# A change to a kernel

A Trainium2 kernel in raw Bass. Each change is traced through the code before it is run; then its result is given, and at the end why.

## The inputs

From the reference program:

~~~python
D_MODEL = 1024
BATCH = 1
SEQ = 1024
DEPTH = 1
CHUNK = 64
N_MEM = 256
EPS = 1e-6
NEG = -1e30
A_HEADS = 8
A_KV_HEADS = 2
A_HEAD_DIM = 64
A_WINDOW = 128
A_WIN_CHUNKS = A_WINDOW // CHUNK
A_WIDTH = A_HEADS * A_HEAD_DIM
B_HEADS = 4
B_QK_DIM = 64
B_V_DIM = 2 * B_QK_DIM
B_WIDTH = B_HEADS * B_V_DIM
B_QBLOCK = 128
M_HEADS = 4
M_HEAD_DIM = 128
M_WIDTH = M_HEADS * M_HEAD_DIM
MIX_WIDTH = A_WIDTH + B_WIDTH + M_WIDTH
IN_SIZES = [
    A_WIDTH,
    A_KV_HEADS * A_HEAD_DIM,
    A_KV_HEADS * A_HEAD_DIM,
    A_WIDTH,
    2 * B_HEADS * B_QK_DIM,
    2 * B_HEADS * B_QK_DIM,
    B_WIDTH,
    B_WIDTH,
    M_WIDTH,
    M_WIDTH,
]
IN_COLS = int(sum(IN_SIZES))
IN_SPLITS = [int(v) for v in np.cumsum(IN_SIZES)[:-1]]
kernel_name = "hybrid_swa_sink_diffattn_memxattn_block"
_drawn_inputs = setup_inputs
def setup_inputs(seed: int = 0) -> dict:
    key = jax.random.key(seed)
    ks = jax.random.split(key, 16)
    f32 = jnp.float32
    x = jax.random.normal(ks[0], (BATCH, SEQ, D_MODEL), f32)
    mem = jax.random.normal(ks[1], (BATCH, N_MEM, D_MODEL), f32)
    w_in = jax.random.normal(ks[2], (DEPTH, D_MODEL, IN_COLS), f32) * D_MODEL ** -0.5
    g_norm = 1.0 + 0.02 * jax.random.normal(ks[3], (DEPTH, D_MODEL), f32)
    a_sinks = 0.5 * jax.random.normal(ks[4], (DEPTH, A_HEADS), f32)
    b_lambda_q1 = 0.1 * jax.random.normal(ks[5], (DEPTH, B_QK_DIM), f32)
    b_lambda_k1 = 0.1 * jax.random.normal(ks[6], (DEPTH, B_QK_DIM), f32)
    b_lambda_q2 = 0.1 * jax.random.normal(ks[7], (DEPTH, B_QK_DIM), f32)
    b_lambda_k2 = 0.1 * jax.random.normal(ks[8], (DEPTH, B_QK_DIM), f32)
    b_subln_g = 1.0 + 0.02 * jax.random.normal(ks[9], (DEPTH, B_V_DIM), f32)
    g_mem = 1.0 + 0.02 * jax.random.normal(ks[10], (DEPTH, D_MODEL), f32)
    w_mem_kv = jax.random.normal(ks[11], (DEPTH, D_MODEL, 2 * M_WIDTH), f32) * D_MODEL ** -0.5
    w_out = jax.random.normal(ks[12], (DEPTH, MIX_WIDTH, D_MODEL), f32) * MIX_WIDTH ** -0.5
    g_final = 1.0 + 0.02 * jax.random.normal(ks[13], (D_MODEL,), f32)
    return {"x": x, "mem": mem, "w_in": w_in, "g_norm": g_norm, "a_sinks": a_sinks,
            "b_lambda_q1": b_lambda_q1, "b_lambda_k1": b_lambda_k1,
            "b_lambda_q2": b_lambda_q2, "b_lambda_k2": b_lambda_k2,
            "b_subln_g": b_subln_g, "g_mem": g_mem, "w_mem_kv": w_mem_kv,
            "w_out": w_out, "g_final": g_final}
def setup_inputs(seed=0):
    import zlib
    import numpy as np
    out = dict(_drawn_inputs(seed))
    spreads = {}
    factors = {'g_norm': 5.28,
     'a_sinks': 8.0,
     'b_lambda_q1': 8.0,
     'b_lambda_q2': 3.511,
     'b_lambda_k2': 5.393,
     'b_subln_g': 8.0,
     'g_mem': 8.0,
     'g_final': 2.741}
    for name, (base, spread) in spreads.items():
        noise = np.random.default_rng([zlib.crc32(name.encode()), seed]).standard_normal(out[name].shape)
        drawn = base * np.exp(spread * noise) if base else spread * noise
        out[name] = __import__('jax').numpy.asarray(drawn.astype(out[name].dtype))
    for name, factor in factors.items():
        out[name] = (out[name] * factor).astype(out[name].dtype)
    return out
~~~

## The kernel

This version passes the check below. Parts that the changes do not touch are left out, as marked.

~~~python
import concourse.bass as bass
from concourse import mybir
from contextlib import ExitStack
from math import prod
F32 = mybir.dt.float32
F32R = mybir.dt.float32r
ALU = mybir.AluOpType
ACT = mybir.ActivationFunctionType
AX = mybir.AxisListType
P = 128
SEQ, D, MEM = 1024, 1024, 256
KT = D // P
ST = SEQ // P
HALF = 512
EPS = 1e-6
CHUNK = 64
HEADS = 4
DK = 64
AQ, AK, AV, AG, BQ, BK, BV, BG, MQ, MG = 0, 512, 640, 768, 1280, 1792, 2304, 2816, 3328, 3840
MIX_TILES = 12
POOL_WO = 2
LAM_INIT = 0.8 - 0.6
QK_SCALE = DK ** -0.5
# ... lines 24 to 32 left out
BETWEEN = {
# ... lines 34 to 36 left out
    (2, 1, 3): [("b_spread", 0, 0)],
# ... lines 38 to 40 left out
    (3, 1, 2): [("b_spread", 1, 0), ("b_scores", 4, 0), ("b_spread", 1, 1), ("b_mix", 0, 0)],
# ... lines 42 to 44 left out
    (4, 1, 2): [("b_mix", 1, 1), ("b_spread", 2, 0), ("b_spread", 2, 1)],
    (4, 1, 3): [("b_scores", 6, 0), ("b_spread", 2, 2), ("b_mix", 2, 0), ("b_mix", 2, 1), ("b_scores", 6, 1)],
# ... lines 47 to 51 left out
    (6, 0, 0): [("b_spread", 3, 0), ("b_spread", 3, 1), ("a_scores", 2), ("a_mix", 0), ("a_spread", 1), ("m_scores", 0), ("a_norm", 2)],
    (6, 0, 1): [("b_spread", 3, 2)],
    (6, 0, 2): [("b_mix", 3, 0), ("m_norm", 0)],
    (6, 0, 3): [("b_spread", 3, 3), ("b_mix", 3, 1)],
# ... lines 56 to 78 left out
HEAD = head_steps()
# ... lines 80 to 98 left out
T_AT = numbered(*[s for s in HEAD if s[0] in ("v_spread", "b_spread", "m_spread", "a_spread", "b_squares")])
T_SPLIT = numbered(*[s for s in HEAD if s[0] in ("v_spread", "b_spread", "m_spread")])
PT_AT = numbered(*[s for s in HEAD if s[0] in ("b_spread", "m_spread", "b_squares")])
PT_MIX = numbered(*[s for s in HEAD if s[0] in ("b_spread", "m_spread")])
assert list(PT_MIX) == [(s[0][0] + "_spread",) + s[1:] for s in HEAD if s[0] in ("b_mix", "m_mix")]
# ... lines 104 to 108 left out
NMIX = len(PT_MIX)
def build(nc, x, mem, w_in, g_norm, a_sinks, lq1, lk1, lq2, lk2, subln_g, g_mem, w_mem_kv, w_out,
          g_final, y):
    mixed = nc.dram_tensor("mixed", (MIX_TILES * P, SEQ), F32).ap()
# ... lines 113 to 120 left out
    begins = {}
    def sb(name, shape, dt=F32):
        begins[name] = place[0]
        t = nc.alloc_sbuf_tensor_at(name, shape, dt, offset=place[0])
        place[0] += (prod(shape[1:]) * 4 + 31) // 32 * 32
        return t
    def sb_over(name, shape, begin, end, dt=F32):
        assert begin + prod(shape[1:]) * 4 <= end, (name, begin, end)
        return nc.alloc_sbuf_tensor_at(name, shape, dt, offset=begin)
    ctx = ExitStack()
    with ctx:
        def sem(name):
            return ctx.enter_context(nc.semaphore(name))
        w_raw = sb("w_raw", [P, 2, KT * P])
        w_hi = sb("w_hi", [P, 2, KT * P], F32R)
        w_lo = sb("w_lo", [P, 2, KT * P], F32R)
        gates = {g: sb(f"gate_{g}", [P, SEQ]) for g in "abm"}
        ident = sb("ident", [P, P])
        ones = sb("ones", [P, P], F32R)
        small = sb("small", [P, 64])
        eps = small[:, 0:1]
        neg_lam = small[:, 1:2]
        subln = small[:, 2:3]
        lam_sums = small[:, 4:6]
        lam_exps = small[:, 6:8]
        ssq = small[:, 8:10]
        std = small[:, 10:12]
        rstd = small[:, 12:14]
        mean_sq = small[:, 40:42]
        newton = small[:, 42:44]
        newton_by = small[:, 44:46]
        rstd_fine = small[:, 46:48]
        y_ssq = small[:, 48:52]
        sink_in = small[:, 16:24]
        sinks = small[:, 24:40]
        stats_b = sb("stats_b", [P, 32])
        b_max = stats_b[:, 0:4]
        b_neg = stats_b[:, 4:8]
        b_sum = stats_b[:, 8:12]
        b_inv = stats_b[:, 12:16]
        stats_m = sb("stats_m", [P, 8])
        m_max, m_neg, m_sum, m_inv = (stats_m[:, 2 * n:2 * n + 2] for n in range(4))
        stats_a = sb("stats_a", [P, 32])
# ... lines 164 to 170 stand in the diff
        x_lo = sb("x_lo", [P, KT, SEQ], F32R)
        logits = sb("logits", [P, 2, 2, SEQ])
        p_hi = sb("p_hi", [P, PT_RING, HALF], F32R)
        p_lo = sb("p_lo", [P, PT_RING, HALF], F32R)
        mk_raw = sb("mk_raw", [P, HEADS, MEM])
        mv_raw = sb("mv_raw", [P, HEADS, 2, P])
        mk_hi = sb("mk_hi", [P, MEM], F32R)
        mk_lo = sb("mk_lo", [P, MEM], F32R)
        mv_hi = sb("mv_hi", [P, 2, P], F32R)
        mv_lo = sb("mv_lo", [P, 2, P], F32R)
        m_probs = sb("m_probs", [P, 2, MEM])
        a_q = sb("a_q", [P, SEQ])
        a_k = sb("a_k", [P, CHUNK + SEQ])
        a_v = sb("a_v", [P, 2 * ST, P])
        a_band = sb("a_band", [P, 4, P])
        a_probs = sb("a_probs", [P, 4, P])
        a_pt = sb("a_pt", [P, 4, P])
        b_out = sb("b_out", [P, CHUNK + SEQ])
        b_bias = sb("b_bias", [P, SEQ + P])
        a_bias = sb("a_bias", [P, 2, 2, P])
        main_end = place[0]
        q_m_hi, q_m_lo = q_b[:, 0, :], q_b[:, 1, :]
        bv_t = b_out[:, 0:SEQ]
        squares = logits[:, 0, 0, :]
        inv_rms = logits[:, 0, 1, :]
        mem_hi = q_b[:, :, :].rearrange("p a n -> p (a n)").rearrange("p (k n) -> p k n", k=KT)
        mem_lo = k_b[:, :, :].rearrange("p a n -> p (a n)").rearrange("p (k n) -> p k n", k=KT)
        mem_raw = [sb_over(f"mem_raw{n}", [P, D], begins["p_hi"] + n * D * 4, begins["mk_raw"]) for n in range(2)]
        rows_raw = [logits[:, 0, 0, :], logits[:, 0, 1, :]]
        rows = [logits[:, 1, 0, :], logits[:, 1, 1, :]]
        g_norm_b, g_mem_b, mv_t = gates["a"], gates["b"], gates["m"]
        av_t = b_out
        lam_in = a_pt[:, :, 0:DK]
        lam_prod = a_band[:, 0:2, 0:DK]
        WO = 2 * D * 4
        wo_begins = [begins["k_b"], begins["q_b"], begins["k_lo"]]
        wo_begins += [begins["x_hi"] + n * WO for n in range(2 * KT * SEQ * 4 // WO)]
        wo = [sb_over(f"wo{j + 1}", [P, 2, D], b, b + WO, F32R)
              for j, b in enumerate(wo_begins[:MIX_TILES - 1])]
        wo_raw = [sb_over(f"wo_raw{j + 1}", [P, D], b + D * 4, b + WO)
                  for j, b in enumerate(wo_begins[:MIX_TILES - 1])]
        MIX = MIX_TILES * P * 4
# ... lines 213 to 219 stand in the diff
                  for n in range(2)]
        rows_begin = begins["mk_hi"]
        x_res = sb_over("x_res", [P, 2, D], rows_begin, begins["b_out"])
        y_row = sb_over("y_row", [P, 2, D], rows_begin + 2 * D * 4, begins["b_out"])
        y_sq = sb_over("y_sq", [P, D], rows_begin + 4 * D * 4, begins["b_out"])
        g_fin = sb_over("g_fin", [P, D], rows_begin + 5 * D * 4, begins["b_out"])
        assert main_end <= nc.sbuf_usable_end, main_end
        acc = ctx.enter_context(nc.psum_tensor("acc", [P, 2, HALF], F32))
        score = ctx.enter_context(nc.psum_tensor("score", [P, S_RING, HALF], F32))
        trans = ctx.enter_context(nc.psum_tensor("trans", [P, T_RING, HALF], F32))
        mixo = ctx.enter_context(nc.psum_tensor("mixo", [P, HALF], F32))
        y_acc = [score[:, 0, :], score[:, 1, :], trans[:, 0, :], trans[:, 1, :]]
        raw_full = [sem("raw_full0"), sem("raw_full1")]
        w_hi_done = sem("w_hi_done")
        w_lo_done = sem("w_lo_done")
        mem_full = [sem("mem_full0"), sem("mem_full1")]
        rows_full = [sem("rows_full0"), sem("rows_full1")]
        consts_full = sem("consts_full")
        gmem_full = sem("gmem_full")
        gnorm_full = sem("gnorm_full")
        rows_std = sem("rows_std")
        rows_sq = sem("rows_sq")
        mean_made = sem("mean_made")
        rows_inv = sem("rows_inv")
        rows_done = sem("rows_done")
        acc_full = sem("acc_full")
# ... lines 246 to 253 left out
        pt_done = sem("pt_done")
# ... lines 255 to 257 left out
        a_mixed = sem("a_mixed")
        o_free = sem("o_free")
        bias_made = sem("bias_made")
        b_neg_made = sem("b_neg_made")
        b_exp = sem("b_exp")
        b_inv_made = sem("b_inv_made")
        b_scaled = sem("b_scaled")
        b_ready = sem("b_ready")
        m_max_made = sem("m_max_made")
        m_neg_made = sem("m_neg_made")
        m_inv_made = sem("m_inv_made")
        m_ready = sem("m_ready")
        mkv_hi = sem("mkv_hi")
        mkv_lo = sem("mkv_lo")
        a_max_made = sem("a_max_made")
        a_top_made = sem("a_top_made")
        a_neg_made = sem("a_neg_made")
        a_off_made = sem("a_off_made")
        a_exp_made = sem("a_exp_made")
        a_den_made = sem("a_den_made")
        a_inv_made = sem("a_inv_made")
        a_ready = sem("a_ready")
        rms_made = sem("rms_made")
        inv_made = sem("inv_made")
        b_normed = sem("b_normed")
        b_gated = sem("b_gated")
        spilled = {g: sem(f"spilled_{g}") for g in "abm"}
        mask_made = sem("mask_made")
        const_made = sem("const_made")
        table_step = sem("table_step")
        lam_exp = sem("lam_exp")
        mix_full = [sem("mix_full0"), sem("mix_full1")]
        mix_last = [sem("mix_last0"), sem("mix_last1")]
        wo_full = [sem(f"wo_full{j}") for j in range(1, MIX_TILES)]
        wo_hi_done = sem("wo_hi_done")
        wo_lo_first = sem("wo_lo_first")
        wo_lo_done = sem("wo_lo_done")
        mix_lo_mid = sem("mix_lo_mid")
        mix_hi_done = sem("mix_hi_done")
        mix_lo_done = sem("mix_lo_done")
        y_full = sem("y_full")
        res_full = [sem("res_full0"), sem("res_full1")]
        gfin_full = sem("gfin_full")
        y_added = [sem("y_added0"), sem("y_added1")]
        y_sqd = sem("y_sqd")
        y_sum = sem("y_sum")
        y_std = sem("y_std")
        y_inv = sem("y_inv")
        y_done = sem("y_done")
        stored = [sem("stored0"), sem("stored1")]
        block = ctx.enter_context(nc.Block())
        def at(number, h, per_turn, before=0):
            return h * per_turn + (before + number + 1)
        def raw_at(w, h):
            return h * (NT // 2 * 32) + 32 * ((PRE_TILES + w) // 2 + 1)
        @block.sync
        def _(sp):
            def load_tile(view, slot, cols, split):
                dst = w_raw[:, slot, :].rearrange("p (k n) -> p k n", k=KT)
                if split is not None:
                    for c in range(2):
                        sp.dma_start(dst[:, :, c * DK:(c + 1) * DK], view[:, :, bass.ds(cols + c * split, DK)])\
# ... lines 320 to 347 left out
            for w in range(2):
                sp.wait_ge(w_lo_done, PRE_TILES - 1 + w)
                load_tile(w_in_v, w, TILES[w][1], 4 * DK)
            def load_head_tile(w, h):
                name, col, two = TILES[w % NT]
                step = DK if two else P
                sp.wait_ge(w_lo_done, at(w - 2, h, NT, PRE_TILES))
                load_tile(w_in_v, w % 2, h * step + (col + (step if w >= NT else 0)), 4 * DK if two else None)
# ... lines 356 to 362 left out
            with sp.Fori(0, HEADS - 1) as h:
# ... lines 364 to 367 left out
            for w in range(2, NT):
                load_head_tile(w, HEADS - 1)
            n_tiles = PRE_TILES + NT * HEADS
            def load_wo(j):
                t, g = divmod(j, 3)
                first = (t * DK, (512 + t * P), (1024 + t * P))[g]
                second = first + (4 * DK if g == 0 else DK)
                dst = wo_raw[j - 1] if j else w_raw[:, 0, :]
                for c, row in enumerate((first, second)):
                    sp.dma_start(dst[c * DK:(c + 1) * DK, :], w_out_v[row:row + DK, :])\
# ... lines 378 to 383 left out
            H = HEADS - 1
# ... lines 385 to 388 left out
            sp.wait_ge(mkv_lo, 2 * HEADS)
# ... lines 390 to 392 left out
            sp.wait_ge(s_free_dve, len(S_BY_DVE) * HEADS)
            load_mix(1, 1, 0)
            sp.wait_ge(s_full, NS * HEADS)
            load_wo(2)
            sp.wait_ge(pt_done, at(PT_MIX[("b_spread", 3, 3)], H, NMIX))
            load_wo(3)
            sp.wait_ge(acc_full, PRE_ACC + 2 * NT * HEADS)
# ... lines 400 to 405 left out
            for g in "mab":
                sp.wait_ge(spilled[g], 16 * HEADS)
            load_mix(0, 0, 1)
            load_mix(1, 1, 1)
            for j in range(10, MIX_TILES):
                load_wo(j)
            sp.wait_ge(t_free, PRE_T + NTB * HEADS)
            sp.wait_ge(pt_done, NMIX * HEADS)
            sp.wait_ge(a_mixed, 4 * HEADS)
# ... lines 415 to 441 left out
        def _(act):
# ... lines 443 to 461 left out
            act.wait_ge(const_made, 1)
# ... lines 463 to 472 left out
            def prologue_step(q, par, more=True):
# ... lines 474 to 480 left out
                for u in range(2):
                    act.wait_ge(t_full, q * 4 + (5 + 2 * par + u))
                    act.activation(x_hi[:, 4 * u:4 * u + 4, bass.ds(q * 2 * P + par * P, P)],
# ... lines 484 to 494 left out
            with act.Fori(0, HEADS) as h:
                def start():
                    act.wait_ge(t_free, 22)
                    act.wait_ge(s_full, h * NS)
                    act.wait_ge(pt_done, h * NMIX)
# ... lines 500 to 509 left out
                def evacuate(w, s):
# ... lines 511 to 515 left out
                    if name == "bk":
                        for c in range(2):
                            for half in range(2):
                                act.activation(k_b[half * DK:(half + 1) * DK, c, cols],
                                               acc[c * DK:(c + 1) * DK, s, :], ACT.Copy).then_inc(acc_part, 1)
                    elif name == "bq":
                        for c in range(2):
                            act.activation(q_b[c * DK:(c + 1) * DK, c, cols], acc[c * DK:(c + 1) * DK, s, :],
                                           ACT.Copy, scale=QK_SCALE).then_inc(acc_part, 1)
                    elif name == "mq":
                        act.wait_ge(s_full, at(S_AT[("b", 7, 1, 1)], h, NS))
                        act.activation(q_m_hi[:, cols], acc[:, s, :], ACT.Copy).then_inc(acc_part, 1)
                    else:
                        g = name[0]
                        act.wait_ge(spilled[g], h * 16)
                        act.activation(gates[g][:, cols], acc[:, s, :], ACT.Tanh, scale=0.5).then_inc(acc_part, 1)
# ... lines 532 to 545 left out
                def v_spread(half):
                    if half == 0:
                        act.wait_ge(pt_done, h * NMIX)
                    take_hi(("v_spread", half), v_hi[:, 4 * half:4 * half + 4, :].rearrange("p j n -> p (j n)"))
                def p_slot_free(n):
                    if n < PT_RING:
                        act.wait_ge(pt_done, h * NMIX)
# ... lines 553 to 555 left out
                    if last in PT_MIX:
                        act.wait_ge(pt_done, at(PT_MIX[last], h, NMIX))
# ... lines 558 to 589 left out
                    act.activation(inv_rms[:, cols], inv_rms[:, cols], ACT.Sqrt).then_inc(rms_made, 1)
                for s in HEAD:
                    if s[0] == "start":
                        start()
                    elif s[0] == "weights":
                        weights(s[1])
                    elif s[0] == "evacuate":
                        evacuate(*s[1:])
                    elif s[0] == "b_scores":
                        b_scores(*s[1:])
                    elif s[0] in ("b_spread", "m_spread"):
                        p_spread(s)
                    elif s[0] == "v_spread":
                        v_spread(s[1])
                    elif s[0] == "m_norm":
                        m_norm(s[1])
                    elif s[0] == "a_scores":
                        a_scores(s[1])
                    elif s[0] == "b_squares":
                        b_squares(s[1])
                    elif s[0] == "b_finish":
                        b_finish(s[1])
            def mix_hi_part(par, js, arrived, full):
                act.wait_ge(arrived[par], full)
                act.activation(mix_hi[par][:, js, :], mix_raw[par][:, js, :], ACT.Copy).then_inc(mix_hi_done, 1)
# ... lines 615 to 620 stand in the diff
            wo_hi_part(1)
            wo_hi_part(2)
            mix_hi_part(0, slice(3, 9), mix_full, 16)
            mix_hi_part(1, slice(3, 9), mix_full, 16)
            for j in range(3, 7):
                wo_hi_part(j)
            mix_hi_part(0, slice(9, 12), mix_last, 16)
            mix_hi_part(1, slice(9, 12), mix_last, 16)
            for j in range(7, MIX_TILES):
                wo_hi_part(j)
            def finish_row(par, z):
                for s in range(2):
                    cols = slice(s * HALF, (s + 1) * HALF)
                    act.wait_ge(y_added[par], z * 2 + (s + 1))
                    act.activation(y_sq[:, cols], y_row[:, par, cols], ACT.Square,
                                   accum_out=y_ssq[:, 2 * par + s:2 * par + s + 1]).then_inc(y_sqd, 1)
                act.wait_ge(y_sum, z * 2 + (par + 1))
                act.activation(std[:, par:par + 1], ssq[:, par:par + 1], ACT.Sqrt, bias=eps, scale=1.0 / D)\
                   .then_inc(y_std, 1)
            with act.Fori(0, ST // 2 - 1) as z:
                for par in range(2):
                    act.wait_ge(y_full, z * 4 + 2 * (par + 1))
                    mix_hi_part(par, slice(0, 9), mix_full, z * 16 + 32)
                    mix_hi_part(par, slice(9, 12), mix_last, z * 16 + 32)
                    finish_row(par, z)
            for par in range(2):
                finish_row(par, ST // 2 - 1)
        @block.gpsimd
        def _(pool):
            pool.memset(eps, EPS).then_inc(const_made, 1)
            pool.memset(ident[:, :], 0.0).then_inc(mask_made, 1)
            pool.wait_ge(mask_made, 1)
            pool.affine_select(out=ident[:, :], in_=ident[:, :], compare_op=ALU.not_equal, fill=1.0,
                               base=0, pattern=[[-1, P]], channel_multiplier=1).then_inc(const_made, 1)
            pool.memset(a_k[:, 0:CHUNK], 0.0).then_inc(const_made, 1)
            pool.iota(b_bias[:, :], [[1, SEQ + P]], base=-(SEQ - P), channel_multiplier=-1,
                      allow_small_or_imprecise_dtypes=True).then_inc(const_made, 1)
            pool.iota(a_bias[:, :, :, :], [[0, 4], [1, P]], base=-CHUNK, channel_multiplier=-1,
                      allow_small_or_imprecise_dtypes=True).then_inc(const_made, 1)
            def split_lo(slot, n):
                for s in range(2):
                    cols = slice(s * HALF, (s + 1) * HALF)
                    pool.wait_ge(w_hi_done, n + (s + 1))
                    last = pool.tensor_tensor(w_lo[:, slot, cols], w_raw[:, slot, cols],
# ... lines 665 to 670 stand in the diff
                    split_lo(1 - par, q * 4 + 2 * (1 + par))
            split_lo(1, 2 * 9)
            split_lo(0, 2 * 10)
            with pool.Fori(0, HEADS) as h:
                def start():
                    pool.wait_ge(mkv_hi, h * 2 + 2)
                    pool.tensor_tensor(mk_lo[:, :], mk_raw[:, bass.ds(h, 1), :].rearrange("p a n -> p (a n)"),
                                       mk_hi[:, :].bitcast(F32), ALU.subtract).then_inc(mkv_lo, 1)
                    pool.tensor_tensor(mv_lo[:, :, :].rearrange("p a n -> p (a n)"),
                                       mv_raw[:, bass.ds(h, 1), :, :].rearrange("p h a n -> p (h a n)"),
                                       mv_hi[:, :, :].rearrange("p a n -> p (a n)").bitcast(F32), ALU.subtract)\
                        .then_inc(mkv_lo, 1)
                def b_combine(i):
                    width = sum(n for _, n in b_pieces(i))
                    pool.wait_ge(b_inv_made, at(i, h, ST))
                    pool.nop(nofuse=True)
                    pool.tensor_scalar(logits[:, i % 2, 1, 0:width], logits[:, i % 2, 1, 0:width],
                                       b_inv[:, 2 * (i % 2) + 1:2 * (i % 2) + 2], neg_lam, ALU.mult, ALU.mult)\
                        .then_inc(b_scaled, 1)
                def m_norm(m):
                    pool.wait_ge(m_inv_made, at(m, h, 4))
                    pool.tensor_tensor(m_probs[:, :, :], m_probs[:, :, :],
                                       m_inv.rearrange("p (a n) -> p a n", n=1).broadcast_to([P, 2, MEM]), ALU.mult)\
                        .then_inc(m_ready, 1)
                def a_norm(m):
                    pool.wait_ge(a_inv_made, at(m, h, 4))
# ... lines 697 to 703 left out
                def b_squares(s):
# ... lines 705 to 707 left out
                    pool.wait_ge(t_full, at(T_AT[("b_spread", 3, 3)], h, NTB, PRE_T))
# ... lines 709 to 725 left out
                    elif s[0] == "b_squares":
                        b_squares(s[1])
            def mix_lo_part(par, js, n):
                pool.wait_ge(mix_hi_done, n + 1)
                pool.tensor_tensor(mix_lo[par][:, js, :], mix_raw[par][:, js, :], mix_hi[par][:, js, :].bitcast(F32),
                                   ALU.subtract).then_inc(mix_lo_done, 1)
            pool.wait_ge(pt_done, NMIX * HEADS)
            pool.wait_ge(t_full, PRE_T + NTB * HEADS)
            for par in range(2):
                mix_lo_part(par, slice(0, 3), par)
            for j in range(1, POOL_WO + 1):
                pool.wait_ge(wo_hi_done, j)
                pool.tensor_tensor(wo[j - 1][:, 1, :], wo_raw[j - 1][:, :], wo[j - 1][:, 0, :].bitcast(F32),
                                   ALU.subtract).then_inc(wo_lo_first, 1)
            mix_lo_part(1, slice(3, 9), 3)
            for par in range(2):
                mix_lo_part(par, slice(9, 12), 4 + par)
            with pool.Fori(0, ST // 2 - 1) as z:
                for par in range(2):
                    for p, js in enumerate((slice(0, 9), slice(9, 12))):
                        mix_lo_part(par, js, z * 4 + (6 + 2 * par + p))
        @block.vector
        def _(dve):
            steps = [0]
            def table(ins):
                steps[0] += 1
                ins.then_inc(table_step, 1)
                dve.wait_ge(table_step, steps[0])
            dve.wait_ge(gmem_full, 16)
            def normalise(raw, par, gain, r):
                one = slice(par, par + 1)
                dve.wait_ge(rows_sq, r + 1)
                dve.tensor_scalar(mean_sq[:, one], ssq[:, one], 1.0 / D, EPS, ALU.mult, ALU.add)\
                   .then_inc(mean_made, 1)
                dve.wait_ge(rows_std, r + 1)
                dve.reciprocal(rstd[:, one], std[:, one]).then_inc(rows_inv, 1)
                dve.wait_ge(mean_made, r + 1)
                dve.wait_ge(rows_inv, r * 4 + 1)
                dve.scalar_tensor_tensor(out=newton[:, one], in0=mean_sq[:, one], scalar=rstd[:, one],
                                         in1=rstd[:, one], op0=ALU.mult, op1=ALU.mult).then_inc(rows_inv, 1)
                dve.wait_ge(rows_inv, r * 4 + 2)
                dve.tensor_scalar(newton_by[:, one], newton[:, one], -0.5, 1.5, ALU.mult, ALU.add)\
                   .then_inc(rows_inv, 1)
                dve.wait_ge(rows_inv, r * 4 + 3)
                dve.tensor_tensor(rstd_fine[:, one], rstd[:, one], newton_by[:, one], ALU.mult).then_inc(rows_inv, 1)
                dve.wait_ge(rows_inv, r * 4 + 4)
                dve.scalar_tensor_tensor(out=rows[par], in0=raw[par][:, 0:D], scalar=rstd_fine[:, one],
                                         in1=gain[:, :], op0=ALU.mult, op1=ALU.mult).then_inc(rows_done, 1)
            for par in range(2):
                normalise(mem_raw, par, g_mem_b, par)
            for par in range(2):
                for u in range(2):
                    dve.wait_ge(t_hi, 2 * par + u + 1)
                    out = slice(4 * u, 4 * u + 4), slice(par * P, (par + 1) * P)
                    dve.tensor_tensor(mem_lo[:, out[0], out[1]], trans[:, u, :].rearrange("p (k n) -> p k n", k=4),
                                      mem_hi[:, out[0], out[1]].bitcast(F32), ALU.subtract).then_inc(t_free, 1)
            dve.wait_ge(gnorm_full, 16)
            normalise(rows_raw, 0, g_norm_b, 2)
            def prologue_step(q, par, more=True):
# ... lines 785 to 787 left out
                dve.tensor_copy(out, acc[:, par, 0:MEM]).then_inc(acc_free, 1)
                if more:
                    normalise(rows_raw, 1 - par, g_norm_b, q * 2 + (3 + par))
                for u in range(2):
                    dve.wait_ge(t_hi, q * 4 + (5 + 2 * par + u))
                    cols = bass.ds(q * 2 * P + par * P, P)
                    dve.tensor_tensor(x_lo[:, 4 * u:4 * u + 4, cols],
                                      trans[:, u, :].rearrange("p (k n) -> p k n", k=4),
                                      x_hi[:, 4 * u:4 * u + 4, cols].bitcast(F32), ALU.subtract)\
# ... lines 797 to 808 left out
            for s in range(2):
                dve.wait_ge(acc_full, 9 + s)
                dve.tensor_copy(av_t[:, CHUNK + s * HALF:CHUNK + (s + 1) * HALF], acc[:, s, :]).then_inc(acc_free, 1)
# ... lines 812 to 821 left out
            dve.wait_ge(const_made, 5)
# ... lines 823 to 826 left out
            masks = [b_bias[0:CHUNK, SEQ - P + CHUNK:SEQ + P], b_bias[CHUNK:P, SEQ:SEQ + P],
# ... lines 828 to 830 left out
            for s in range(2):
                dve.wait_ge(acc_full, 11 + s)
                dve.tensor_copy(a_k[:, CHUNK + s * HALF:CHUNK + (s + 1) * HALF], acc[:, s, :]).then_inc(acc_free, 1)
            for v in range(4):
                dve.wait_ge(t_full, 23 + v)
                dve.tensor_copy(a_v[:, 4 * v:4 * v + 4, :].rearrange("p c n -> p (c n)"), trans[:, v % 2, :])\
                   .then_inc(t_free, 1)
            with dve.Fori(0, HEADS) as h:
                def start():
                    dve.wait_ge(s_free_dve, h * len(S_BY_DVE))
                    dve.tensor_scalar(b_bias[:, :], b_bias[:, :], 0.25, None, ALU.mult).then_inc(bias_made, 1)
                    dve.tensor_scalar(a_bias[:, :, :, :], a_bias[:, :, :, :], 0.5, None, ALU.mult)\
                       .then_inc(bias_made, 1)
                    dve.wait_ge(bias_made, h * 2 + 2)
                parts = {"bk": 4, "bq": 2, "bv": 0, "aq": 0, "ag": 1, "mq": 1, "mg": 1, "bg": 1}
                per_turn = 2 * sum(parts.values())
                before = {}
                n = 0
                for w, (name, _, _) in enumerate(TILES):
                    for s in range(2):
                        n += parts[name]
                        before[(w, s)] = n
                def evacuate(w, s):
                    name = TILES[w][0]
                    cols = slice(s * HALF, (s + 1) * HALF)
                    if name == "bv":
                        dve.wait_ge(b_gated, h * 2)
                    if parts[name]:
                        dve.wait_ge(acc_part, h * per_turn + before[(w, s)])
                    else:
                        dve.wait_ge(acc_full, at(2 * w + s, h, 2 * NT, PRE_ACC))
# ... lines 862 to 868 stand in the diff
                            ps = slice(c * DK, (c + 1) * DK)
                            po = slice((1 - c) * DK, (2 - c) * DK)
                            last = dve.scalar_tensor_tensor(out=q_b[po, c, cols], in0=acc[ps, s, :], scalar=QK_SCALE,
                                                            in1=q_b[ps, c, cols].bitcast(F32), op0=ALU.mult,
                                                            op1=ALU.subtract)
                    elif name == "bv":
                        last = dve.tensor_copy(bv_t[:, cols], acc[:, s, :])
                    elif name == "aq":
                        last = dve.tensor_scalar(a_q[:, cols], acc[:, s, :], QK_SCALE, None, ALU.mult)
                    elif name == "mq":
                        last = dve.tensor_tensor(q_m_lo[:, cols], acc[:, s, :], q_m_hi[:, cols].bitcast(F32),
                                                 ALU.subtract)
                    else:
                        g = gates[name[0]]
                        last = dve.scalar_tensor_tensor(out=g[:, cols], in0=g[:, cols], scalar=1.0,
                                                        in1=acc[:, s, :], op0=ALU.add, op1=ALU.mult)
                    last.then_inc(acc_free, 1)
                def b_scores(i, p):
                    if p == 0 and i >= 2:
                        g = i // 2 - 1
                        dve.wait_ge(t_full, at(T_AT[("b_spread", g, g)], h, NTB, PRE_T))
                    elif p == 0:
                        dve.wait_ge(t_full, h * NTB + PRE_T)
                        dve.wait_ge(b_normed, h * 2)
                    if p == 0 and i >= 1:
                        dve.wait_ge(b_neg_made, at(i - 1, h, ST))
                    pieces = b_pieces(i)
                    a, n = pieces[p]
                    for c in range(2):
# ... lines 898 to 900 left out
                        rel = SEQ - P - i * P + a
# ... lines 902 to 926 left out
                def gate(g, m):
# ... lines 928 to 930 left out
                    else:
                        dve.wait_ge(pt_done, at(PT_MIX[("m_spread", m)], h, NMIX))
# ... lines 933 to 937 left out
                def b_take(g):
                    if g == 0:
                        dve.wait_ge(t_full, at(T_AT[("v_spread", 1)], h, NTB, PRE_T))
                    dve.wait_ge(pt_done, at(PT_MIX[("b_spread", g, g)], h, NMIX))
# ... lines 942 to 953 left out
                def a_scores(m):
                    dve.wait_ge(a_ready, at(m - 1, h, 4) if m else h * 4)
                    for g in range(2):
# ... lines 957 to 959 left out
                        for c in range(2):
                            ps = slice(c * CHUNK, (c + 1) * CHUNK)
                            bias = a_bias[ps, g, 0:2, :] if m == 0 else \
                                a_bias[ps, g, 1:2, :].broadcast_to([CHUNK, 2, P])
                            last = dve.tensor_tensor(a_band[ps, 2 * g:2 * g + 2, :], s[ps, :, c * CHUNK:c * CHUNK + P],
# ... lines 965 to 1007 left out
                for s in HEAD:
# ... lines 1009 to 1016 left out
                    elif s[0] == "v_spread":
                        half = s[1]
                        take_lo(s, v_lo[:, 4 * half:4 * half + 4, :].rearrange("p j n -> p (j n)"),
                                v_hi[:, 4 * half:4 * half + 4, :].rearrange("p j n -> p (j n)"))
                    elif s[0] in ("b_spread", "m_spread"):
# ... lines 1022 to 1045 left out
            dve.wait_ge(pt_done, NMIX * HEADS)
            dve.wait_ge(t_full, PRE_T + NTB * HEADS)
            dve.tensor_tensor(mix_lo[0][:, 3:9, :], mix_raw[0][:, 3:9, :], mix_hi[0][:, 3:9, :].bitcast(F32),
                              ALU.subtract).then_inc(mix_lo_mid, 1)
            for j in range(POOL_WO + 1, MIX_TILES):
# ... lines 1051 to 1077 left out
        def _(pe):
# ... lines 1079 to 1090 left out
            pe.wait_ge(const_made, 2)
# ... lines 1092 to 1102 left out
            with pe.Fori(0, 4) as q:
                for par in range(2):
                    pe.wait_ge(w_lo_done, q * 2 + (par + 1))
                    pe.wait_ge(acc_free, q * 2)
                    for k in range(KT):
                        w = slice(k * P, (k + 1) * P)
                        last = product(acc[:, par, 0:MEM], w_hi[:, par, w], w_lo[:, par, w], mem_hi[:, k, :],
                                       mem_lo[:, k, :], k == 0, k == KT - 1)
                    last.then_inc(acc_full, 1)
                    pe.wait_ge(rows_done, q * 2 + (par + 3))
                    for u in range(2):
                        pe.wait_ge(t_free, q * 4 + (2 * par + u + 3))
                        spread_rows(par, u)
            def project(w, s, k):
                tile = slice(k * P, (k + 1) * P)
                cols = slice(s * HALF, (s + 1) * HALF)
                return product(acc[:, s, :], w_hi[:, w % 2, tile], w_lo[:, w % 2, tile], x_hi[:, k, cols],
                               x_lo[:, k, cols], k == 0, k == KT - 1)
            for n in (8, 9):
                pe.wait_ge(w_lo_done, n + 1)
                for s in range(2):
                    unit = 8 + 2 * (n - 8) + s
                    pe.wait_ge(acc_free, unit - 1)
                    pe.wait_ge(t_free, 12 + 8 * s)
                    for k in range(KT):
                        last = project(n, s, k)
                    last.then_inc(acc_full, 1)
                if n == 8:
                    for v in range(2):
                        pe.wait_ge(t_free, 19 + v)
                        for b in range(4):
# ... lines 1134 to 1140 stand in the diff
                for b in range(4):
                    c = 4 * v + b
                    last = pe.transpose(trans[:, v % 2, b * P:(b + 1) * P], av_t[:, c * CHUNK:c * CHUNK + P],
                                        ident[:, :])
                last.then_inc(t_full, 1)
            with pe.Fori(0, HEADS) as h:
                def s_bank(key):
                    n = S_AT[key]
                    if n < S_RING:
                        pe.wait_ge(s_free_dve, h * len(S_BY_DVE))
                        pe.wait_ge(s_free_act, h * len(S_BY_ACT))
                    else:
                        last = S_UNITS[n - S_RING]
                        if last in S_BY_DVE:
                            pe.wait_ge(s_free_dve, at(S_BY_DVE[last], h, len(S_BY_DVE)))
                        else:
                            pe.wait_ge(s_free_act, at(S_BY_ACT[last], h, len(S_BY_ACT)))
                    return score[:, n % S_RING, :]
                def t_bank(step):
                    n = T_AT[step]
                    pe.wait_ge(t_free, at(n - T_RING, h, NTB, PRE_T))
                    return trans[:, n % T_RING, :]
                def o_bank(key):
                    n = O_AT[key]
                    pe.wait_ge(o_free, at(n - 1, h, NO) if n else h * NO)
                    return mixo[:, 0:MEM]
                def project_quarter(w, s, q):
                    if q == 0:
                        if s == 0:
                            pe.wait_ge(w_lo_done, at(w, h, NT, PRE_TILES))
                        pe.wait_ge(acc_free, at(2 * w + s - 2, h, 2 * NT, PRE_ACC))
                    for k in (2 * q, 2 * q + 1):
                        last = project(w, s, k)
                    if q == 3:
                        last.then_inc(acc_full, 1)
                def b_scores(i, p):
                    if i == 0:
                        pe.wait_ge(acc_free, at(3, h, 2 * NT, PRE_ACC))
                    rows_i = slice(i * P, (i + 1) * P)
# ... lines 1180 to 1189 stand in the diff
                        pe.wait_ge(acc_free, at(5, h, 2 * NT, PRE_ACC))
                    out = t_bank(("v_spread", half))
                    for j in range(4):
                        cols = slice((4 * half + j) * P, (4 * half + j + 1) * P)
                        last = pe.transpose(out[:, j * P:(j + 1) * P], bv_t[:, cols], ident[:, :])
                    last.then_inc(t_full, 1)
                def b_spread(g, u):
                    if u == 0:
                        pe.wait_ge(b_ready, at(2 * g + 1, h, ST))
                    out = t_bank(("b_spread", g, u))
                    for j in range(2):
                        for i in range(2):
                            last = pe.transpose(out[:, (2 * j + i) * P:(2 * j + i + 1) * P],
                                                logits[:, i, 0, (2 * u + j) * P:(2 * u + j + 1) * P], ident[:, :])
                    last.then_inc(t_full, 1)
                def p_slot(step):
                    pe.wait_ge(t_free, at(T_AT[step], h, NTB, PRE_T))
                    return PT_AT[step] % PT_RING
                def b_mix(g, u):
                    if g == 0:
                        pe.wait_ge(t_free, at(T_AT[("v_spread", 1)], h, NTB, PRE_T))
                    out = o_bank(("b_mix", g)) if u == 0 else mixo[:, 0:MEM]
                    slot = p_slot(("b_spread", g, u))
                    for j in range(2):
                        cols = slice(j * MEM, (j + 1) * MEM)
                        last = product(out, v_hi[:, 2 * u + j, :], v_lo[:, 2 * u + j, :], p_hi[:, slot, cols],
                                       p_lo[:, slot, cols], u == 0 and j == 0, u == g and j == 1)
                    last.then_inc(pt_done, 1)
# ... lines 1218 to 1235 left out
                def m_mix(m):
# ... lines 1237 to 1242 left out
                    last.then_inc(pt_done, 1)
                def a_scores(m):
# ... lines 1245 to 1247 left out
                    for i in range(2):
                        t = 2 * m + i
                        for g in range(2):
                            ps = slice(g * DK, (g + 1) * DK)
                            last = pe.matmul(outs[g][:, i * MEM:i * MEM + 3 * CHUNK], a_q[ps, t * P:(t + 1) * P],
                                             a_k[ps, t * P:t * P + 3 * CHUNK], start=True, stop=True,
# ... lines 1254 to 1262 left out
                def a_mix(m):
                    out = o_bank(("a_mix", m))
                    pe.wait_ge(t_free, at(T_AT[("a_spread", m)], h, NTB, PRE_T))
                    for i in range(2):
                        for c in range(2):
                            chunk = 2 * (2 * m + i) + c
                            for g in range(2):
                                ps = slice(g * DK, (g + 1) * DK)
                                last = pe.matmul(out[ps, i * P + c * CHUNK:i * P + (c + 1) * CHUNK], a_v[:, chunk, ps],
# ... lines 1272 to 1281 left out
                for s in HEAD:
# ... lines 1283 to 1288 left out
                    elif s[0] == "b_spread":
                        b_spread(*s[1:])
# ... lines 1291 to 1308 left out
            def y_product(par, s, j):
                cols = slice(s * HALF, (s + 1) * HALF)
                return product(y_acc[2 * par + s], mix_hi[par][:, j, :], mix_lo[par][:, j, :], w_out_hi[j][:, cols],
                               w_out_lo[j][:, cols], j == 0, j == MIX_TILES - 1)
            def w_out_ready(j):
                if j == 0:
                    pe.wait_ge(w_lo_done, PRE_TILES + NT * HEADS + 1)
# ... lines 1316 to 1319 left out
            pe.wait_ge(t_free, PRE_T + NTB * HEADS)
            pe.wait_ge(s_free_dve, len(S_BY_DVE) * HEADS)
            pe.wait_ge(s_free_act, len(S_BY_ACT) * HEADS)
# ... lines 1323 to 1331 left out
            for par in range(2):
                pe.wait_ge(mix_lo_done, 4 + par)
                for s in range(2):
                    for j in range(7, MIX_TILES):
# ... lines 1336 to 1338 left out
            with pe.Fori(0, ST // 2 - 1) as z:
                for par in range(2):
                    pe.wait_ge(mix_lo_done, z * 4 + (7 + 2 * par))
                    for s in range(2):
                        pe.wait_ge(y_added[par], z * 2 + (s + 1))
                        for j in range(MIX_TILES):
# ... lines 1345 to 1348 left out
def kernel(**inputs):
# ... lines 1350 to 1358 left out
    args.append(nc.dram_tensor("out_y", (1, SEQ, D), F32, kind="ExternalOutput").ap())
# ... lines 1360 to 1362 left out
~~~

## The check

Each version is built for the chip and then run in the instruction-level simulator with its race detector on. The run must end, and the outputs must be finite and agree with the reference within bounds. A version can fail by a data race, a semaphore race, a deadlock, NaN or inf, wrong values, a read of memory that it has not written, or a refusal by the build. The simulator fills memory that was never written with NaN and refuses most reads of bytes that still belong to an earlier tile. The race detector takes semaphore waits and drains, with what follows from them, as order. Queue order serves between TensorE's matmuls and transposes, except in the row-tile case below; on another engine it does not order a compute instruction's write after an earlier compute instruction's read, whatever the distance. It also counts as data races, when nothing orders them, two engines on one PSUM bank and 32-partition quadrant, reads included; two matmuls from different row tiles of one tiling mode into one bank and quadrant; and two Pool instructions in which different Q7 cores both read or both write the same 16 partitions, the cores being counted from each operand's start partition. A wait on an engine's compute instruction covers its earlier compute instructions. Most reads of SBUF or PSUM bytes last written under another tensor's name are refused, padding included.

## Change 1, to the kernel above

~~~diff
--- before.py
+++ after.py
@@ -164,7 +164,7 @@
         a_max, a_top, a_neg, a_off, a_exp, a_sum, a_den, a_inv = (stats_a[:, 4 * n:4 * n + 4] for n in range(8))
         q_b = sb("q_b", [P, 2, SEQ], F32R)
         k_b = sb("k_b", [P, 2, SEQ], F32R)
-        k_lo = sb("k_lo", [P, SEQ], F32R)
+        k_lo = sb("k_lo", [P, 2, SEQ], F32R)
         v_hi = sb("v_hi", [P, ST, P], F32R)
         v_lo = sb("v_lo", [P, ST, P], F32R)
         x_hi = sb("x_hi", [P, KT, SEQ], F32R)
@@ -213,7 +213,7 @@
         spread_end = begins["mk_raw"] + 2 * HEADS * MEM * 4
         mix_raw = [sb_over("mix_raw0", [P, MIX_TILES, P], spread_end - MIX, spread_end),
                    sb_over("mix_raw1", [P, MIX_TILES, P], begins["b_bias"], main_end)]
-        mix_hi = [sb_over("mix_hi0", [P, MIX_TILES, P], main_end, nc.sbuf_usable_end, F32R),
+        mix_hi = [sb_over("mix_hi0", [P, MIX_TILES, P], begins["v_hi"], begins["x_hi"], F32R),
                   sb_over("mix_hi1", [P, MIX_TILES, P], begins["logits"] + 2 * SEQ * 4, begins["p_hi"], F32R)]
         mix_lo_begin = begins["logits"] + 2 * SEQ * 4 + MIX
         mix_lo = [sb_over(f"mix_lo{n}", [P, MIX_TILES, P], mix_lo_begin + n * MIX, spread_end - MIX, F32R)
@@ -615,6 +615,7 @@
             def wo_hi_part(j):
                 act.wait_ge(wo_full[j - 1], 32)
                 act.activation(wo[j - 1][:, 0, :], wo_raw[j - 1][:, :], ACT.Copy).then_inc(wo_hi_done, 1)
+            act.wait_ge(pt_done, at(PT_MIX[("b_spread", 3, 3)], HEADS - 1, NMIX))
             mix_hi_part(0, slice(0, 3), mix_full, 16)
             act.wait_ge(t_full, at(T_AT[("b_spread", 3, 3)], HEADS - 1, NTB, PRE_T))
             mix_hi_part(1, slice(0, 3), mix_full, 16)
@@ -665,6 +666,8 @@
                                               w_hi[:, slot, cols].bitcast(F32), ALU.subtract)
                 last.then_inc(w_lo_done, 1)
             pool.memset(av_t[:, 0:CHUNK], 0.0).then_inc(const_made, 1)
+            for c in range(2):
+                pool.memset(k_lo[(1 - c) * DK:(2 - c) * DK, c, :].bitcast(F32), 0.0).then_inc(const_made, 1)
             split_lo(0, 0)
             with pool.Fori(0, 4) as q:
                 for par in range(2):
@@ -862,7 +865,7 @@
                     if name == "bk":
                         for c in range(2):
                             ps = slice(c * DK, (c + 1) * DK)
-                            last = dve.tensor_tensor(k_lo[ps, cols], acc[ps, s, :], k_b[ps, c, cols].bitcast(F32),
+                            last = dve.tensor_tensor(k_lo[ps, c, cols], acc[ps, s, :], k_b[ps, c, cols].bitcast(F32),
                                                      ALU.subtract)
                     elif name == "bq":
                         for c in range(2):
@@ -1134,7 +1137,7 @@
                             last = pe.transpose(trans[:, v, b * P:(b + 1) * P],
                                                 mv_t[:, (4 * v + b) * P:(4 * v + b + 1) * P], ident[:, :])
                         last.then_inc(t_full, 1)
-            pe.wait_ge(const_made, 6)
+            pe.wait_ge(const_made, 8)
             pe.wait_ge(acc_free, 10)
             for v in range(4):
                 pe.wait_ge(t_free, 21 + v)
@@ -1180,10 +1183,9 @@
                     a, n = b_pieces(i)[p]
                     for c in range(2):
                         out = s_bank(("b", i, p, c))[:, 0:n]
-                        ps = slice(c * DK, (c + 1) * DK)
                         pe.matmul(out, q_b[:, c, rows_i], k_b[:, c, a:a + n], start=True, stop=False,
                                   skip_group_check=True)
-                        pe.matmul(out, q_b[ps, c, rows_i], k_lo[ps, a:a + n], start=False, stop=True,
+                        pe.matmul(out, q_b[:, c, rows_i], k_lo[:, c, a:a + n], start=False, stop=True,
                                   skip_group_check=True).then_inc(s_full, 1)
                 def v_spread(half):
                     if half == 0:
~~~

### Trace

1. The hunks in order.
- H1: `k_lo` grows from `[P, SEQ]` to `[P, 2, SEQ]` F32R, 4096 to 8192 bytes per partition. Later `begins` move up by 4096.
- H2: `mix_hi0` moves from `main_end` onto `begins["v_hi"]`..`begins["x_hi"]`.
- H3: ACT gains `wait_ge(pt_done, at(PT_MIX[("b_spread", 3, 3)], HEADS - 1, NMIX))` before the first `mix_hi_part(0, ...)`.
- H4: Pool gains two memsets of `k_lo[...].bitcast(F32)`, each raising `const_made`.
- H5: DVE writes `k_lo[ps, c, cols]`.
- H6: PE waits for `const_made` 8 instead of 6.
- H7: the second B score matmul takes 128 rows, `q_b[:, c, rows_i]` against `k_lo[:, c, a:a + n]`, into the `score` bank.

2. Space. Does it fit? Before, the end of use was `main_end` + MIX, with MIX = 12·128·4 = 6144 bytes for `mix_hi0`. After, it is old `main_end` + 4096, which is 2048 bytes lower. `mix_hi0` needs 6144 of v_hi + v_lo = 4096 + 4096 = 8192, so `sb_over`'s assert holds. `spread_end`, `mix_lo_begin` and `rows_begin` are relative to `begins` and move together.

3. `wo_begins[2] = begins["k_lo"]`, WO = 8192. Before, `wo3` covered k_lo (4096) plus v_hi (4096). Now it covers exactly k_lo. `wo_raw3` is the upper half, `k_lo[:, 1, :]`.
- `load_wo(3)` follows `sp.wait_ge(s_full, NS * HEADS)`. The last reader of k_lo is the H7 matmul with `.then_inc(s_full, 1)`, so it has finished.
- DVE's last k_lo write precedes that matmul through `pe.wait_ge(acc_free, at(3, ...))`.
- ACT's write of `wo[2][:, 0, :]` over `k_lo[:, 0, :]` follows `wo_full[2]` at 32, and so follows the same chain.

4. `const_made` counts, all from Pool in order: eps 1, affine_select 2, a_k 3, b_bias 4, a_bias 5, av_t 6, memset c=0 7, memset c=1 8. ACT's wait at 1, PE's at 2 and DVE's at 5 still name the same instructions, since the new increments come last. PE's 8 covers av_t (6) and both memsets. One engine's compute instructions raise it, so no value can be met by different increments.

5. The memsets. c=0 writes partitions 64..127 of `k_lo[:, 0, :]`. c=1 writes partitions 0..63 of `k_lo[:, 1, :]`. Both are SBUF and fp32, starting at 64 or 0.
- Does the Q7 rule bite, with cores counted from each operand's start partition? In memset c=0, core 0 writes partitions 64..79. In the preceding `pool.memset(av_t[:, 0:CHUNK])` core 4 writes those partitions, and in the following `split_lo` core 4 writes them in `w_lo`.
- The bytes belong to different tensors (`k_lo`, `b_out`, `w_lo`).
- The Trainium skill, "GPSIMD Engine Reference", warns of a Pool instruction that reads partitions which a different core wrote in the previous one. No Pool instruction reads k_lo.
- The two memsets share no partition.
- Whether the detector counts such pairs without shared bytes is not stated. On shared bytes there is no pair.

6. The name under which the zeros are written. `.bitcast(F32)` is a view of `k_lo`, so the writer's tensor name is `k_lo`. Fp32 zero is the all-zero word, exact when read as F32R. The printed lines contain no check on an F32 write into an F32R tensor that later feeds a matmul, so this stays an open risk that cannot decide the verdict.

7. Is anything laid over k_lo in the prologue? `mem_hi` is on `q_b` and `mem_lo` on `k_b`, each 8·256·4 = 8192 bytes, which is exactly those tensors. `mem_raw` starts at `begins["p_hi"]`. Only `wo3` and, in its upper half, `wo_raw3` overlay k_lo, after the last head's score matmuls. The zeros persist for h = 0..3.

8. DVE's writes. c=0 covers partitions 0..63 of plane 0, and c=1 covers partitions 64..127 of plane 1. These are the halves that the memsets skip, so Pool and DVE bytes are disjoint. With s = 0, 1 giving columns 0..511 and 512..1023, all four quarters are written before the first read: two by Pool (PE wait 8) and two by DVE (`acc_free` at(3) = PRE_ACC + 4 for h=0).
- Write after read for h = 1..3: the matmul now also reads the zero halves, which nobody rewrites. The DVE-written halves are read by the same instructions as before.
- The chain is `act.wait_ge(s_full, h * NS)` in `start`, then ACT's `k_b` copies raising `acc_part`, then `dve.wait_ge(acc_part, ...)` with parts["bk"] = 4. For h=3 this is `s_full` ≥ 3·NS.

9. Values. For c=0, `q_b[0:64, 0]` is q_hi (ACT) and `q_b[64:128, 0]` is q_lo (`out=q_b[po, c, cols]`). `k_b[:, 0]` holds k_hi on both halves.
- The first matmul gives q_hi·k_hi + q_lo·k_hi.
- The second gives q_hi·k_lo on rows 0..63 plus q_lo·0 on rows 64..127.
- For c=1 the halves swap: q_hi and k_lo sit on 64..127, and q_lo meets zeros on 0..63.
- q_lo is finite and already read by the first matmul, so the added term is 0 and the sum is unchanged.
- Shapes are K=128, M=128, N=n, the same as the `start=True` matmul before it. Both use the full array, so no row-tile conflict arises in the bank. No wait went with the removed `ps` line.

10. `mix_hi0` over v. Tiles 0..7 lie on v_hi (512 bytes each) and tiles 8..11 on the first 2048 bytes of v_lo.
- The readers of v are `b_mix(g, u)`, ending in `last.then_inc(pt_done, 1)`. The assert on `PT_MIX` maps the order of mixes to the spread keys, so ("b_spread", 3, 3) numbers b_mix(3, 3), the last B mix.
- H3 waits for 3·NMIX + number + 1, the same value SP uses before `load_wo(3)`.
- The Trainium skill, "PSUM — Partial Sum Buffer", states that matmuls start and complete in program order, so that increment covers every earlier read of v_hi and v_lo.
- DVE's `take_lo` writes v_lo and reads v_hi, and `b_mix` at g=0 waits `t_free` of ("v_spread", 1). Those accesses therefore precede the wait too.
- ACT's own v_hi write lies on the same chain.
- Later ACT writes (3..9, 9..12, the z loop) follow H3's wait in ACT's stream.

11. Can H3 hang? ACT reaches it after its head loop, having issued all its spreads. b_mix(3, 3) needs only `t_free` from head-loop work. SP already waits on the same count, and `mix_full[0]` is not needed by PE before that mix.

12. Readers of `mix_hi0`. Pool's `mix_lo_part` waits for `mix_hi_done`, and every slice is written under the name `mix_hi0` by ACT first. DVE's wait before reading `mix_hi[0][:, 3:9, :]` is partly in left-out lines. That writer and reader pair is unchanged by the move. No printed line reads v after the head loop.

13. Weighing. No fault is certain on any schedule. The riskiest new access is ACT's write of `mix_hi0` over v_hi and v_lo, closed by H3's `pt_done` wait. Next is PE's read of the zero halves of k_lo, closed by `pe.wait_ge(const_made, 8)`. Possible but not shown by the printed lines are a build refusal of the bitcast memset (step 6) and a Q7 pairing report on the memset that starts at partition 64 (step 5). The version is expected to pass.

Verdict before the run: it passes the check (chance of passing: 70 in 100).

### Result

The version failed with a data race.

~~~text
RaceCondition: Serialization hazard (Pool instruction with Q7 core 4 writing SBUF partitions 64-79 then Pool instruction with Q7 core 0 writing SBUF partitions 64-79): the earlier instruction is Pool instruction #12 and engine Pool is only synchronized with Pool instructions through #6 when the current instruction issues; two Q7 cores both reading, or both writing, the same 16 SBUF partitions at the same time can corrupt data and hang the Pool engine (seen on trn2 hardware). Make the Pool engine wait for the earlier instruction's completion before it issues the current one.
Earlier instruction:
I-1162 :  PL Memset out=[dt.float32@b_out_84_set:[[1088, 128], [1, 64]]] mode=Const constant=0  update:S[const_made]++1
Current instruction:
I-1163 :  PL Memset out=[dt.float32@k_lo_63_set+131072:[[2048, 64], [1, 1024]]] mode=Const constant=0  update:S[const_made]++1
~~~

## Trying a fix

Step 5 named this pair but wrongly excused it for unshared bytes: #12 is the `av_t` memset, core 4; `k_lo+131072` is memset c=0, core 0. `split_lo` would conflict next. One memset starting at partition 0 cures both sides and needs no Pool wait; `const_made` then ends at 7.

~~~diff
--- before.py
+++ after.py
@@ -667,6 +667,5 @@
                 last.then_inc(w_lo_done, 1)
             pool.memset(av_t[:, 0:CHUNK], 0.0).then_inc(const_made, 1)
-            for c in range(2):
-                pool.memset(k_lo[(1 - c) * DK:(2 - c) * DK, c, :].bitcast(F32), 0.0).then_inc(const_made, 1)
+            pool.memset(k_lo[:, :, :].bitcast(F32), 0.0).then_inc(const_made, 1)
             split_lo(0, 0)
             with pool.Fori(0, 4) as q:
@@ -1138,5 +1137,5 @@
                                                 mv_t[:, (4 * v + b) * P:(4 * v + b + 1) * P], ident[:, :])
                         last.then_inc(t_full, 1)
-            pe.wait_ge(const_made, 8)
+            pe.wait_ge(const_made, 7)
             pe.wait_ge(acc_free, 10)
             for v in range(4):
~~~

Every core now writes its own 16 partitions, as in the neighbouring Pool instructions. The new overlap is DVE overwriting zeroed halves: PE passes `const_made` 7 before the transposes that raise `t_full` 23 to 26, and DVE waits for those before its head loop. The count reaches 7, so PE cannot hang there. Space is unchanged. The remaining risk is a second fault in the `mix_hi0` move, whose ordering rests partly on left-out lines. Chance of passing: 86 in 100.

The patched version passed the check.

The run confirms that one memset of all of `k_lo` from partition 0 needs no Pool wait. It passed in the simulator; the patched version was not run on a chip. The patch cures the fault: each Q7 core keeps its own partitions. It gives up only the disjoint zeroing, since DVE now overwrites half of the zeros. That `split_lo` "would conflict next" was not run.

## Why change 1 failed

The deciding rule comes from the check: different Q7 cores that both write the same 16 partitions need a wait or an explicit drain between them, even in different tensors. Before the change every printed Pool operand started at partition 0, so in those lines each group of 16 partitions kept one core and this rule asked for no wait.

The message says that such a pair can corrupt data and hang the Pool engine, as seen on trn2 hardware.

The trace in hindsight. Step 5 dismissed the pair with "Whether the detector counts such pairs without shared bytes is not stated." The check states its rule in partitions ("both write the same 16 partitions") and sets no condition on bytes. The step left that condition open and tested the pair only for shared bytes and against the skill's read-after-write warning. It never looked for a Pool wait between the `av_t` memset and the c=0 memset, and the printed lines have none.

Step 13 ranked this as "not shown by the printed lines", though the rule and both memsets were printed. Its "No fault is certain on any schedule." is false: no wait orders the `av_t` memset before the c=0 memset on any schedule.

Step 6's doubt was no fault: the failing version built, and the patched version keeps `.bitcast(F32)` and passed. The counts in steps 2, 4 and 10 recount correctly.

To carry over. When a change adds or moves a Pool compute instruction, number the Q7 cores from each operand's start partition and compare them with every other Pool compute instruction that no wait or drain orders with it, neighbouring or not and whatever tensors it touches. If different cores both read or both write the same 16 partitions, make Pool wait for the earlier one's completion or drain before it issues the later one, start the operand where each core keeps its own partitions, or issue one of the two on another engine.
